# A change to a kernel

A Trainium2 kernel in raw Bass. Each change is traced through the code before it is run; then its result is given, and at the end why.

## The inputs

From the reference program:

~~~python
D_MODEL = 1024
BATCH = 1
SEQ = 512
DEPTH = 1
ATTN_WIDTH = D_MODEL // 2
ATTN_HEAD_DIM = 64
ATTN_QK_DIM = ATTN_HEAD_DIM // 2
ATTN_HEADS = ATTN_WIDTH // ATTN_HEAD_DIM
POOL_WIDTH = D_MODEL // 4
POOL_WINDOWS = (2, 4, 8, 16)
POOL_GROUPS = len(POOL_WINDOWS)
POOL_GROUP_DIM = POOL_WIDTH // POOL_GROUPS
CONV_WIDTH = D_MODEL // 4
CONV_GROUPS = 4
CONV_K = 3
MIX_WIDTH = ATTN_WIDTH + POOL_WIDTH + CONV_WIDTH
IN_WIDTH = 3 * ATTN_WIDTH + POOL_WIDTH + 3 * CONV_WIDTH
D_FF = ((8 * D_MODEL // 3 + 255) // 256) * 256
Q_BLOCK = 128
EPS = 1e-6
N_MEM = 256
BLOCK = 128
FOX_HEADS = 8
FOX_HD = 64
SWA_HEADS = 8
SWA_KV_HEADS = 2
SWA_HD = 64
WINDOW = 128
MEM_HEADS = 4
MEM_HD = 128
N_BRANCH = 3
PEER_HEADS = 8
N_KEYS = 128
N_EXPERTS = N_KEYS * N_KEYS
PEER_QD = 256
PEER_TOPK = 16
PEER_CHUNK = 128
NEG_INF = -1e30
FOX_W = FOX_HEADS * FOX_HD
SWA_W = SWA_HEADS * SWA_HD
SWA_KV_W = SWA_KV_HEADS * SWA_HD
MEM_W = MEM_HEADS * MEM_HD
_drawn_inputs = setup_inputs
def setup_inputs(seed=0):
    out = dict(first_inputs(seed))
    for name, value in second_inputs(seed + 1).items():
        if name != "x":
            out[name + "_2"] = value
    return out
def setup_inputs(seed=0):
    import zlib
    import numpy as np
    out = dict(_drawn_inputs(seed))
    spreads = {}
    factors = {'lambda_q1': 8.0,
     'lambda_k1': 8.0,
     'lambda_q2': 5.238,
     'lambda_k2': 8.0,
     'norm1_g_2': 5.862,
     'b_gate_2': 8.0,
     'fox_q_g_2': 8.0,
     'fox_k_g_2': 8.0,
     'swa_q_g_2': 8.0,
     'swa_k_g_2': 8.0,
     'swa_sinks_2': 37.2,
     'mem_norm_g_2': 8.0,
     'mem_q_g_2': 8.0,
     'mem_k_g_2': 8.0,
     'norm2_g_2': 40.035}
    for name, (base, spread) in spreads.items():
        noise = np.random.default_rng([zlib.crc32(name.encode()), seed]).standard_normal(out[name].shape)
        drawn = base * np.exp(spread * noise) if base else spread * noise
        out[name] = jnp.asarray(drawn.astype(out[name].dtype))
    for name, factor in factors.items():
        out[name] = (out[name] * factor).astype(out[name].dtype)
    return out
~~~

## The kernel

This version passes the check below. Parts that the changes do not touch are left out, as marked.

~~~python
from contextlib import ExitStack
import concourse.bass as bass
from concourse import mybir
P = 128
T = 512
QT = T // P
D = 1024
KD = D // P
DFF = 2816
FT = DFF // P
FFN_GROUPS = (8, 8, 6)
HEADS = 8
# ... lines 13 to 18 left out
KEYS = 128
TOPK = 16
# ... lines 21 to 27 left out
N_ADA = 6 * D // 256
# ... lines 29 to 32 left out
PAIRS = KEYS // 2
GT = 64
TD = T - P
GB = TD // GT
HOTS = 8
U_PICKS = 9
U_BLOCKS = ((8, 0), (8, 0), (8, 0), (8, 0), (8, 0), (4, 3))
assert HEADS + U_PICKS + sum(a + b for a, b in U_BLOCKS) == PAIRS and len(U_BLOCKS) == GB and GB % 2 == 0
# ... lines 41 to 48 stand in the diff
V_AHEAD = 3
F32 = mybir.dt.float32
F32R = mybir.dt.float32r
U32 = mybir.dt.uint32
I32 = mybir.dt.int32
ALU = mybir.AluOpType
# ... lines 55 to 65 left out
TABLES = [("ident", 128), ("mean_all", 128), ("mean_64", 128), ("mean_128", 128), ("distance", 896),
# ... lines 67 to 78 left out
    def take(self, sem, k=1):
        self.count[sem.name] = self.count.get(sem.name, 0) + k
        self.eng.wait_ge(sem, self.count[sem.name])
def build(nc, x_in, stream, cols_in, tables_in, mem_in, keys_in, u_rows, v_rows, out):
    g_dram = nc.dram_tensor("gates_dram", [GB, P, KEYS, GT], F32, kind="Internal").ap()
    gelu_dram = nc.dram_tensor("gelu_dram", [PAIRS, P, 2, TD], F32, kind="Internal").ap()
    with ExitStack() as ctx:
        def sb(name, shape, dt=F32):
            return ctx.enter_context(nc.sbuf_tensor(name, shape, dt))
        def sem(name):
            return ctx.enter_context(nc.semaphore(name))
        X = sb("X", [P, KD, T])
        with nc.sbuf_tensor("A_plain", [P, KD, T], F32) as A_plain:
            pass
        A_hi = sb("A_hi", [P, KD, T], F32R)
        with nc.sbuf_tensor("A_lo_plain", [P, KD, T], F32) as A_lo_plain:
            pass
        A_lo = sb("A_lo", [P, KD, T], F32R)
        with nc.sbuf_tensor("B_plain", [P, KD, T], F32) as B_plain:
            pass
        B_hi = sb("B_hi", [P, KD, T], F32R)
        with nc.sbuf_tensor("B_lo_plain", [P, KD, T], F32) as B_lo_plain:
# ... lines 101 to 103 left out
        with nc.sbuf_tensor("W_plain", [P, 4, SLAB], F32) as W_plain:
# ... lines 105 to 107 left out
        tab = sb("tab", [P, 512])
        ident_r = sb("ident_r", [P, P], F32R)
# ... lines 110 to 119 left out
        two_banks = [ctx.enter_context(nc.psum_tensor(f"banks{2 * i}", [P, 1024], F32)) for i in range(4)]
        bank = [two_banks[i // 2][:, 512 * (i % 2):512 * (i % 2) + 512] for i in range(8)]
# ... lines 122 to 131 left out
        ident, mean_all, mean_64, mean_128 = (tab[:, i * P:(i + 1) * P] for i in range(4))
# ... lines 133 to 135 left out
        S = [at(512 * i, 512) for i in range(8)]
# ... lines 137 to 156 left out
        keys = at(0, 16, KEYS)
# ... lines 158 to 162 left out
        rest_a = at(7168, 2, KEYS)
# ... lines 164 to 167 left out
        iota_psum = bank[0][:, 0:KEYS]
        iota16_psum = bank[0][:, KEYS:KEYS + TOPK]
        top_f = [bank[2 + q // 2][:, 256 * (q % 2):256 * (q % 2) + 256].rearrange("p (h s) -> p h s", h=HEADS)
                 for q in range(QT)]
        eq = at(8720, 2048)
        picks = at(10768, QT, 3, P)
# ... lines 174 to 184 stand in the diff
        gelu_out = B_plain[:, 0:4, :]
        u_got = [(B_lo_plain[:, 2 * i:2 * i + 2, :] if i < 4 else B_plain[:, 2 * i - 4:2 * i - 2, :])
                 .rearrange("p a b -> p (a b)") for i in range(U_GOT)]
        v_got = [at(8192 + D * i, D) for i in range(V_GOT)]
        v_first = (N_ADA + N_MID + PAIRS) % 2
        v_hi = [W_hi[:, v_first, :], W_hi[:, 1 - v_first, :], *(B_hi[:, 4 * i:4 * i + 4, :].rearrange("p a b -> p (a b)")
# ... lines 191 to 229 left out
        hot_ready, hot_used = sem("hot_ready"), sem("hot_used")
# ... lines 231 to 233 left out
        a_ready, gelu_ready, act_ready = sem("a_ready"), sem("gelu_ready"), sem("act_ready")
        act_hi_ready, act_lo_ready = sem("act_hi_ready"), sem("act_lo_ready")
        x_done, stored = sem("x_done"), sem("stored")
        index_ready = sem("index_ready")
        u_gathered, v_gathered = [sem(f"u_gathered{i}") for i in range(U_GOT)], [sem(f"v_gathered{i}") for i in range(V_GOT)]
# ... lines 239 to 244 stand in the diff
        NORMS = {
            "first": (X, T, lambda k: gs[:, 0, k:k + 1], lambda k: mod[:, k:k + 1], "A"),
            "ffn": (X, T, lambda k: gs[:, 1, k:k + 1], lambda k: mod[:, 24 + k:25 + k], "A"),
            "final": (X, T, lambda k: c_("g_final", k), None, None),
            "second": (X, T, lambda k: c_("g_norm1", k), None, "A"),
            "mem": (mem_t, MEM, lambda k: c_("g_mem", k), None, "B"),
            "peer": (X, T, lambda k: c_("g_norm2", k), None, "A"),
# ... lines 252 to 286 left out
        NORM_ORDER = ("first", "ffn", "final", "second", "mem", "peer")
# ... lines 288 to 295 left out
        c_rows = c_row.unsqueeze(1).to_broadcast([P, 2, D])
        ada_places = [at(4096 + SLAB * i, SLAB) for i in range(4)] + \
            [t[:, 4 * i:4 * i + 4, :].rearrange("p a b -> p (a b)") for t in (B_plain, B_lo_plain) for i in range(2)]
        c_psum = two_banks[0][:, :]
# ... lines 300 to 303 left out
        def _(sp):
            base = N_ADA + N_MID + PAIRS
            sp.dma_start(c_row, cols_in[:, N_COLS:N_COLS + D]).then_inc(c_loaded, 16)
# ... lines 307 to 332 left out
            def value_slab(s, j):
                slot = (base + j) % 2
                sp.wait_ge(slab_split, s + (j + base - N_ADA - 1))
                sp.dma_start(raw[:, slot, :], stream[s + (base + j), :, :]).then_inc(slab_loaded[slot], 16)
            def two_pairs(s, d):
# ... lines 338 to 340 left out
                else:
                    for j in range(2):
                        sp.wait_ge(g_stored[j], 8 * STORES * GB)
# ... lines 344 to 348 left out
                sp.dma_start(g_in[:, d, :].rearrange("p (q x) -> p q x", q=GB),
# ... lines 350 to 365 left out
        def _(pool):
# ... lines 367 to 376 left out
            def split(s, j, ada=N_ADA - ADA_FIRST):
                pool.wait_ge(slab_loaded[j], s * 8 + (8 * ada + 16))
                if not isinstance(s, int) or s >= 2:
                    pool.wait_ge(slab_used, s + (j - 1))
                def high(part):
                    cols = slice(PART * part, PART * part + PART)
                    pool.tensor_copy(W_hi[:, j, cols], raw[:, j, cols]).then_inc(slab_half, 1)
                def low(part):
                    cols = slice(PART * part, PART * part + PART)
# ... lines 386 to 388 left out
                pool.tensor_tensor(beat[:, :], zero[:, :], zero[:, :], ALU.add)
# ... lines 390 to 400 left out
            pool.wait_ge(c_ready, 2)
            for s in range(ADA_FIRST, N_ADA):
                pool.wait_ge(slab_loaded[s % 2], 8 * (s - s % 2 + ADA_LATER_AT - ADA_FIRST) + 16)
                w = ada_rows(raw[:, s % 2, :])
                pool.tensor_tensor(w, w, c_rows, ALU.mult).then_inc(ada_times_c, 1)
# ... lines 406 to 429 stand in the diff
                if N_MID + PAIRS + 2 <= s < n:
                    p = s - (N_MID + PAIRS)
                    pool.wait_ge(v_half, p - 1)
                    pool.tensor_tensor(v_lo[p % 4], raw[:, s % 2, :], v_hi[p % 4].bitcast(F32), ALU.subtract)\
                        .then_inc(slab_split, 1)
                k = V_GATHERS * (s - (N_MID + PAIRS + 1))
                for i in range(k + V_GATHERS * V_AHEAD if k else 0, min(SLOTS, k + V_GATHERS * (V_AHEAD + 1))):
                    gather(i, v_got, v_rows, v_gathered, v_added)
        @block.tensor
        def _(pe):
# ... lines 440 to 442 left out
            mm = pe.matmul
# ... lines 444 to 476 left out
            def product(to, pairs):
                n = len(pairs)
                for i, ((lh, ll), (rh, rl)) in enumerate(pairs):
                    mm(to, lh, rh, start=i == 0, stop=False)
                    mm(to, lh, rl, start=False, stop=False)
                    last = mm(to, ll, rh, start=False, stop=i == n - 1)
                return last
            def w_tile(slot, a, n=P):
                return W_hi[:, slot, a:a + n], W_lo[:, slot, a:a + n]
            def act_tile(which, k, a=0, n=T):
                hi, lo = (A_hi, A_lo) if which == "A" else (B_hi, B_lo)
                return hi[:, k, a:a + n], lo[:, k, a:a + n]
            def features_on_partitions(which, n_slabs, kts=KD, n=T, beside=iter(())):
                for _ in range(n_slabs):
                    slot = slab()
                    for m in range(2):
                        b = lin()
                        last = product(bank[b][:, 0:n], [(w_tile(slot, 256 * k + P * m), act_tile(which, k, 0, n))
# ... lines 495 to 497 left out
            def behind_split(which, ks=range(KD), waits=range(KD), n_slabs=1, stride=256, ahead=None):
# ... lines 499 to 501 left out
                for k in ks:
# ... lines 503 to 506 left out
                    for i, b in enumerate(banks):
                        lh, ll = w_tile(slots[i // per_slab], stride * k + P * (i % per_slab))
                        rh, rl = act_tile(which, k)
# ... lines 510 to 518 left out
            def tokens_on_partitions(which, n_slabs, blocks, first=0, width=256, beside=iter(())):
                for _ in range(n_slabs):
                    if width == 256:
                        slot = slab()
                    else:
                        slot = (N_ADA + at_["slab"] - 1) % 2
# ... lines 525 to 561 left out
            def head_norm(*names):
                def mean_of(g, mean, n):
                    take(square_ready)
                    b = work()
                    mm(bank[4 + b][:, 0:n], mean, S[g % 2][:, 0:n], start=True, stop=True).then_inc(work_ready[b], 1)
# ... lines 567 to 572 left out
            def attention(kind):
# ... lines 574 to 577 left out
                gate = {"signals": []}
                def scores(u):
                    h, q = us[u]
                    if kind == "fox" and q == 0:
                        b = work()
                        mm(bank[4 + b][:, :], ident[0:HEADS, h:h + 1].to_broadcast([HEADS, P]), c_heads,
                           start=True, stop=True, skip_group_check=True).then_inc(work_ready[b], 1)
                    for p in range(a["parts"]):
                        b = work()
                        w = P * (a["k1"](q) - a["k0"](q))
                        if kind == "diff":
                            rows = slice(64 * (h % 2) + 32 * p, 64 * (h % 2) + 32 * p + 32)
# ... lines 590 to 593 left out
                        last = mm(bank[4 + b][:, 0:w], a["q"](h, p)[:, P * q:P * q + P],
                                  a["k"](h, p)[:, P * a["k0"](q):P * a["k1"](q)], start=True, stop=kind != "fox",
                                  skip_group_check=True)
                        if kind == "fox":
                            last = mm(bank[4 + b][:, w - P:w], ident, causal, start=False, stop=True,
                                      skip_group_check=True)
# ... lines 600 to 631 left out
                        (lh, ll), (rh, rl) = w_tile(gate["slot"], 256 * k + P * (m % 2)), act_tile("A", k)
# ... lines 633 to 699 left out
            for n, g in enumerate(FFN_GROUPS):
# ... lines 701 to 703 left out
                features_on_partitions("A", g - (n == 0))
# ... lines 705 to 710 left out
            norm("second")
            stage()
            behind_split("A")
            stage()
            for br in BRANCHES:
                features_on_partitions("A", 1)
                if br == "fox":
                    b = lin()
                    lin_done(product(bank[b][0:HEADS, :], [((wf_hi[:, k, :], wf_lo[:, k, :]), act_tile("A", k))
                                                           for k in range(KD)]), b)
                    beside = head_norm("fox_q", "fox_k")
                    features_on_partitions("A", 2, beside=beside)
                    tokens_on_partitions("A", 2, QT, beside=beside)
                    stage()
                elif br == "swa":
                    beside = head_norm("swa_q", "swa_k")
                    features_on_partitions("A", 1, beside=beside)
                    slot = slab()
                    b = lin()
                    lin_done(product(bank[b][:, :], [(w_tile(slot, 256 * k), act_tile("A", k))
                                                     for k in range(KD)]), b)
                    next(beside)
                    tokens_on_partitions("A", 1, QT, first=P, width=P, beside=beside)
                else:
                    norm("mem")
                    features_on_partitions("A", 1)
# ... lines 737 to 746 left out
                slot = slab()
                for m in range(4):
                    b = lin()
                    last = product(bank[b][:, :], [(w_tile(slot, 512 * k + P * m), act_tile("B", k))
# ... lines 751 to 761 left out
            behind_split("A", n_slabs=1)
            stage()
            take(act_stage)
            def u_half(s, odd, j, before=N_MID, token=None):
                slot = (N_ADA + before + odd + (s if isinstance(s, int) else 0)) % 2
# ... lines 767 to 775 stand in the diff
                    if k == KD - 1:
                        last.then_inc(slab_used if j else a_ready, 1)
                    if token:
                        token(k)
            def u_slabs(first, n):
                for s in range(first, first + n):
                    for j in range(2):
                        u_half(s, 0, j)
            for h in range(HEADS):
                if h:
                    features_on_partitions("A", 1)
# ... lines 787 to 789 left out
                for q in range(QT):
                    b = work()
                    for half in range(2):
                        last = mm(bank[4 + b][:, KEYS * half:KEYS * half + KEYS],
                                  peer_q[:, h % 2, half, P * q:P * q + P], keys[:, 2 * h + half, :],
                                  start=True, stop=True)
                    last.then_inc(work_ready[b], 1)
                    if q in (1, 2):
                        u_half(h, 0, q - 1, before=at_["slab"] - h)
# ... lines 799 to 810 stand in the diff
                    last = pe.transpose(bank[6 + b][:, P * i:P * i + P], picks[:, q, i, :], ident)
                last.then_inc(turn_ready[b], 1)
# ... lines 813 to 824 stand in the diff
                            j = per_half * half + k // every
                            if j % 4 == 0:
                                pe.wait_ge(g_copied, t + (GT * q + j + 4))
                            pe.wait_ge(hot_ready, t + (GT * q + j + 1))
                            mm(bank[4 + j // 4 % 2][:, P * (j % 4):P * (j % 4) + P], hot[j % HOTS][0],
                               hot[j % HOTS][1], start=True, stop=True).then_inc(hot_used, 1)
                        u_half(s, first + half // 2, half % 2, token=token)
                u_slabs(first + with_tokens, between)
# ... lines 833 to 839 stand in the diff
                              skip_group_check=True)
                last.then_inc(x_rows_ready, 1)
            def outputs_of(s, i, final=False):
                pe.wait_ge(slab_split, s + (i + N_MID + PAIRS + 1))
                pe.wait_ge(act_lo_ready, s + (i + 1))
                def part(q, half, j):
                    to = two_banks[q][:, 512 * half:512 * half + 512]
                    lh, ll = act_tile("A", 2 * i + j, P * q, P)
                    cols = slice(D * j + 512 * half, D * j + 512 * half + 512)
                    rh, rl = v_hi[i][:, cols], v_lo[i][:, cols]
                    mm(to, lh, rh, start=False, stop=False, skip_group_check=True)
                    mm(to, ll, rh, start=False, stop=False, skip_group_check=True)
                    return mm(to, lh, rl, start=False, stop=final and j == 1, skip_group_check=True)
                if final:
                    for q in range(QT - 1):
                        for half in range(2):
                            for j in range(2):
                                last = part(q, half, j)
                        last.then_inc(block_done, 1)
                else:
                    for j in range(2):
                        for q in range(QT - 1):
                            for half in range(2):
                                last = part(q, half, j)
                    last.then_inc(slab_used, 1)
            with pe.Fori(0, PAIRS - 7, 4) as s:
# ... lines 866 to 870 left out
        def _(act):
# ... lines 872 to 878 left out
            def stage_end():
                act.drain().then_inc(act_stage, 1)
                take(dve_stage)
# ... lines 882 to 893 left out
            def copy_to(to, width=T, scale=1.0):
                tile(lambda b: act.activation(to, b[:, 0:width], ACT.Copy, scale=scale))
# ... lines 896 to 951 left out
            def attention(kind):
# ... lines 953 to 959 left out
                for u in range(len(us) + 3):
                    if u < len(us):
                        h, q = us[u]
                        w = P * (a["k1"](q) - a["k0"](q))
                        for p in range(a["parts"]):
# ... lines 965 to 973 left out
                            act.activation(p_place(kind, u, p, turn0)[:, 0:w], L_SLOTS[kind][i % places][:, 0:w],
                                           ACT.Exp, scale=-1.0, bias=small[:, 24 + i % places:25 + i % places],
                                           accum_out=small[:, 28 + i % 4:29 + i % 4]).then_inc(exp_ready, 1)
# ... lines 977 to 1004 left out
            def silu_of_c(n):
                if n > 1:
                    act.dma_start(c_row, cols_in[:, N_COLS:N_COLS + D]).then_inc(c_loaded, 16)
# ... lines 1008 to 1010 left out
            act.dma_start(tab[:, :], tables_in[:, 0:512]).then_inc(const_loaded, 16)
# ... lines 1012 to 1028 left out
            for i in range(4):
# ... lines 1030 to 1032 left out
                act.activation(B_hi[:, i, :], Qt[:, i, :], ACT.Copy).then_inc(hi_ready, 1)
# ... lines 1034 to 1042 left out
            for i in range(4):
                act.activation(A_hi[:, i, :], Kt[:, i, :], ACT.Copy).then_inc(hi_ready, 1)
# ... lines 1045 to 1067 left out
            for g in FFN_GROUPS:
                for i in range(g):
# ... lines 1070 to 1072 left out
                    act.activation(B_hi[:, i, :], S[2 + i % 2], ACT.Copy).then_inc(hi_ready, 1)
# ... lines 1074 to 1155 left out
            act.drain().then_inc(act_stage, 1)
# ... lines 1157 to 1162 left out
            act.drain().then_inc(act_stage, 1)
            def gelus(s, odd=0, tokens=None):
                p = (s + odd) % 2 if isinstance(s, int) else odd % 2
                out_ = gelu_out[:, 2 * p:2 * p + 2, :]
                for j in range(2):
                    if tokens:
                        tokens(j)
                    if j == 0:
                        act.wait_ge(a_ready, s + (odd + 1))
                        if not isinstance(s, int) or s >= 2:
                            act.wait_ge(gelu_stored[p], s * 8 + (odd - p) * 8)
# ... lines 1174 to 1183 stand in the diff
                    act.wait_ge(work_ready[n % 2], n // 2 + 1)
                for half in range(2):
                    copy_to(peer_q[:, h % 2, half, :])
                gelus(h)
            at_["work"] += QT * HEADS
            gelus(HEADS)
            take(small_ready)
            act.activation(eq[:, 512:1024], eq[:, 0:512], ACT.Exp).then_inc(small_done, 1)
# ... lines 1192 to 1201 stand in the diff
            stage_end()
            act.drain().then_inc(g_copied, 8)
            def store_gates(q, part):
                if part == 0:
                    act.wait_ge(g_copied, 8 + GT * (q + 1))
                e = KEYS // STORES
                act.dma_start(g_dram[q][:, e * part:e * part + e, :].rearrange("p e t -> p (e t)"),
                              g_stage[:, q % 2, GT * e * part:GT * e * part + GT * e])\
                    .then_inc(g_stored[q % 2], 16)
            first = U_AT
            for q, (with_tokens, between) in enumerate(U_BLOCKS):
                if q >= 2:
                    act.wait_ge(g_stored[q % 2], 16 * STORES * (q // 2))
                stage = g_stage[:, q % 2, :].rearrange("p (e t) -> p e t", t=GT)
                per_half = GT // (2 * with_tokens)
                def tokens(half):
                    for i in range(per_half // 4):
                        j = per_half * half + 4 * i
                        act.wait_ge(hot_used, GT * q + j + 4 + HOTS)
# ... lines 1221 to 1226 stand in the diff
                        per_slab = STORES // 4
                        for part in range(per_slab * s, min(STORES, per_slab * s + per_slab)):
                            store_gates(q - 1, part)
                for s in range(between):
                    for part in range(STORES // 2 * s, STORES // 2 * (s + 1) if s < 2 else 0):
                        store_gates(q, part)
                    gelus(first + with_tokens + s)
                first += with_tokens + between
            act.wait_ge(u_dotted, SLOTS)
            act.activation(dots, dots, ACT.Gelu).then_inc(dots_gelu, 1)
            def high(p):
# ... lines 1238 to 1241 left out
                act.activation(v_hi[p % 4], raw[:, slab % 2, :], ACT.Copy).then_inc(v_half, 1)
            def operand(p):
# ... lines 1244 to 1246 left out
                act.activation(A_hi[:, 2 * (p % 4):2 * (p % 4) + 2, 0:TD],
                               prod[p % 3].rearrange("p (i t) -> p i t", i=2), ACT.Copy).then_inc(act_hi_ready, 1)
# ... lines 1249 to 1256 left out
            act.wait_ge(v_added, SLOTS)
            act.activation(y_tok[:, QT - 1, 0:512], bank[6][:, :], ACT.Copy).then_inc(x_done, 1)
            for q in range(QT - 1):
                act.wait_ge(block_done, q + 1)
                act.wait_ge(x_done, 2 * q + 2)
                act.activation(y_tok[:, q, 0:512], bank[2 * q][:, :], ACT.Copy).then_inc(x_done, 1)
        @block.vector
        def _(dve):
# ... lines 1265 to 1271 left out
            def stage_end():
                dve.drain().then_inc(dve_stage, 1)
                take(act_stage)
# ... lines 1275 to 1291 left out
            def rest(k, source, to, first, n=T, followed=True):
                take(hi_ready)
                hi, lo = (A_hi, A_lo) if to == "A" else (B_hi, B_lo)
# ... lines 1295 to 1300 left out
            def norm(name, before=None):
# ... lines 1302 to 1305 left out
                hi, lo = (A_hi, A_lo) if to == "A" else (B_hi, B_lo)
# ... lines 1307 to 1311 left out
                for k in range(KD + 1):
                    if k < KD and to:
                        dve.scalar_tensor_tensor(out=bank[6 + k % 2][:, 0:n], in0=src[:, k, :], scalar=gain(k), in1=root,
                                                 op0=ALU.mult, op1=ALU.mult).then_inc(whole_ready, 1)
                    elif k < KD:
                        dve.scalar_tensor_tensor(out=src[:, k, :], in0=src[:, k, :], scalar=gain(k), in1=root,
                                                 op0=ALU.mult, op1=ALU.mult).then_inc(x_normed, 1)
# ... lines 1319 to 1332 left out
                dve.drain().then_inc(work_free[w % 2], 1)
# ... lines 1334 to 1346 left out
            def attention(kind):
# ... lines 1348 to 1351 left out
                def logits(u):
# ... lines 1353 to 1362 left out
                    for p in range(a["parts"]):
# ... lines 1364 to 1370 left out
                        first, times = 3.0e38, -1.0
# ... lines 1372 to 1375 left out
                        elif kind == "swa":
                            bias, first = swa_bias[:, h % 2, 256 - w:256], small[:, 48 + h:49 + h]
# ... lines 1378 to 1382 left out
                def normalise(u):
# ... lines 1384 to 1391 left out
                    sums = small[:, 28 + j % 4:28 + j % 4 + parts]
# ... lines 1393 to 1397 left out
                    if kind == "diff":
                        p1 = p_place(kind, u, 1, n0)
                        step(dve.tensor_scalar(p1, p1, inv[:, 1:2], small[:, 6:7], ALU.mult, ALU.mult))
                        dve.scalar_tensor_tensor(out=S[4 + u % 2], in0=p0, scalar=inv[:, 0:1], in1=p1,
                                                 op0=ALU.mult, op1=ALU.add).then_inc(p_ready, 1)
                    else:
                        dve.tensor_scalar(S[4 + u % 2][:, 0:w], p0[:, 0:w], inv, None, ALU.mult).then_inc(p_ready, 1)
# ... lines 1405 to 1415 left out
            for h in range(HEADS):
                rows = slice(64 * (h % 2), 64 * (h % 2) + 64)
                dve.memset(small[rows, 12 + h // 2:13 + h // 2], -(2.0 ** (h + 1)) * 32 ** -0.5)
            def first_modulations(*slabs):
                for s in slabs:
                    dve.wait_ge(ada_loaded[s], 16)
                    for m in range(2):
                        w = ada_places[s][:, D * m:D * m + D]
                        dve.scalar_tensor_tensor(out=w, in0=w, scalar=1.0, in1=c_psum, op0=ALU.mult, op1=ALU.mult,
                                                 accum_out=mod[:, 2 * s + m:2 * s + m + 1])
# ... lines 1426 to 1447 left out
            def first_modulation():
                first_modulations(ADA_FIRST - 1)
                step(dve.drain())
# ... lines 1451 to 1473 left out
            step(dve.drain())
            for i in range(2):
# ... lines 1476 to 1482 left out
                dve.tensor_tensor(y, y, b_gate_t[:, i, :], ALU.mult).then_inc(whole_ready, 1)
# ... lines 1484 to 1486 left out
            for g in range(2):
# ... lines 1488 to 1494 left out
                for r, sums in ((0, a), (1, b)):
                    rows = slice(64 * r, 64 * r + 64)
                    step(dve.tensor_tensor(S[g][rows, :], sums[rows, 8:8 + T], recip_cnt[g][rows, :], ALU.mult))
                    step(dve.tensor_tensor(S[g][rows, :], S[g][rows, :], u[rows, 8:8 + T], ALU.subtract))
            dve.drain().then_inc(diff_ready, 1)
            for g in range(2):
# ... lines 1501 to 1504 left out
                dve.drain().then_inc(whole_ready, 1)
# ... lines 1506 to 1522 left out
            for i in range(5):
                if i < 4:
                    take(root_spread)
                    o = Ot[:, i, :]
                    dve.scalar_tensor_tensor(out=o, in0=o, scalar=small[:, 8 + i:9 + i], in1=head_root(w % 2, i)[:, :],
                                             op0=ALU.mult, op1=ALU.mult).then_inc(whole_ready, 1)
                if i >= 1:
                    rest(i - 1, Ot[:, i - 1, :], "B", 0)
            dve.drain().then_inc(work_free[w % 2], 1)
# ... lines 1532 to 1559 left out
            for g in FFN_GROUPS:
                for i in range(g):
# ... lines 1562 to 1566 left out
                    dve.drain().then_inc(whole_ready, 1)
# ... lines 1568 to 1573 left out
            norm("second")
            stage_end()
            for br in BRANCHES:
                skip(4)
                if br == "fox":
                    n = at_["tile"]
                    tile(lambda b: dve.tensor_scalar(forget, b[0:HEADS, :], c_("b_forget")[0:HEADS, :], None, ALU.add))
                    dve.wait_ge(lin_free[n % 4], n // 4 + 1)
                    dve.scalar_tensor_tensor(out=forget_abs, in0=forget, scalar=-1.0, in1=forget,
                                             op0=ALU.mult, op1=ALU.min).then_inc(small_ready, 1)
# ... lines 1584 to 1586 left out
                    dve.tensor_tensor_scan(c_heads, forget_low, forget_ln, 0.0, ALU.add, ALU.subtract)
# ... lines 1588 to 1601 left out
                for i in range(4):
                    dve.drain().then_inc(whole_ready, 1)
                split(4, lambda i: o[:, i, :], "B")
                stage_end()
                for i in range(KD):
                    take(gate_ready)
                    n = at_["tile"]
                    if br == "fox":
                        tile(lambda b: dve.tensor_tensor(merged[:, i, :], gate_t[i], b[:, :], ALU.mult))
                    else:
                        tile(lambda b: dve.tensor_tensor(S[2], gate_t[i], b[:, :], ALU.mult))
                        dve.wait_ge(lin_free[n % 4], n // 4 + 1)
                        step(dve.tensor_tensor(merged[:, i, :], merged[:, i, :], S[2], ALU.add))
                stage_end()
            for i in range(KD):
                dve.drain().then_inc(whole_ready, 1)
# ... lines 1618 to 1622 left out
            dve.drain().then_inc(dve_stage, 1)
            take(act_stage, 2)
            def top16(sources, values, indices, rests):
# ... lines 1626 to 1629 left out
                    dve.max_index(i[:, 0:8], v[:, 0:8], s)
                for s, v, r in zip(sources, values, rests):
                    ins = dve.match_replace(r, v[:, 0:8], s, -3.0e38)
                step(ins)
                for v, r in zip(values, rests):
                    ins = dve.max(v[:, 8:16], r)
# ... lines 1636 to 1641 stand in the diff
                for q in range(QT):
                    b, n = work()
                    c = cand[:, q % 2, :]
                    first, second = (top_v[:, q, h, TOPK * i:TOPK * i + TOPK] for i in range(2))
                    second_psum = bank[4 + b][:, 2 * KEYS:2 * KEYS + TOPK]
                    top16([bank[4 + b][:, KEYS * i:KEYS * i + KEYS] for i in range(2)], [first, second],
                          [top_iu[:, q, h, TOPK * i:TOPK * i + TOPK] for i in range(2)],
                          [rest_a[:, i, :] for i in range(2)])
                    step(dve.tensor_copy(second_psum, second))
                    dve.tensor_tensor(c[:, 0:16], second_psum, first[:, 0:1].to_broadcast([P, TOPK]), ALU.add)
                    dve.tensor_tensor(c[:, 72:80], first[:, 8:16], second_psum[:, 0:1].to_broadcast([P, 8]), ALU.add)
                    dve.tensor_tensor(c[:, 16:72].rearrange("p (i j) -> p i j", i=7),
                                      first[:, 1:8].unsqueeze(2).to_broadcast([P, 7, 8]),
                                      second_psum[:, 0:8].unsqueeze(1).to_broadcast([P, 7, 8]),
                                      ALU.add).then_inc(work_free[b], 1)
# ... lines 1657 to 1661 left out
            dve.tensor_tensor(d, sv, sv[:, :, 0:1].to_broadcast([P, QT * HEADS, TOPK]), ALU.subtract)\
                .then_inc(small_ready, 1)
            iwu = iw.bitcast(U32)
# ... lines 1665 to 1667 left out
            dve.tensor_copy(iota_psum, iota)
# ... lines 1669 to 1675 left out
            dve.scalar_tensor_tensor(out=last_rows, in0=row, scalar=9.0, in1=place, op0=ALU.is_equal, op1=ALU.mult)
            dve.tensor_scalar(first_i, row, -1.0, 0.0, ALU.add, ALU.max)
            step(dve.tensor_scalar(eights, row, 1.0, 8.0, ALU.is_equal, ALU.mult))
            step(dve.tensor_tensor(first_j, place, eights, ALU.add))
            dve.tensor_tensor(sel[:, 0, :, :].rearrange("p q s -> p (q s)"), last_rows, first_i, ALU.add)
# ... lines 1681 to 1686 left out
            step(dve.tensor_reduce(gsum, ex, AX, ALU.add))
            step(dve.reciprocal(gsum, gsum))
            step(dve.tensor_tensor(picks[:, :, 2, :].rearrange("p q (h s) -> p q h s", h=HEADS),
                                   ex.rearrange("p (q h) s -> p q h s", q=QT),
                                   gsum.rearrange("p (q h) -> p q h", q=QT).unsqueeze(3)
                                   .to_broadcast([P, QT, HEADS, TOPK]), ALU.mult))
            for q in (QT - 1, *range(QT - 1)):
                for i in range(2):
                    step(dve.tensor_tensor(eq3, sel[:, i, q, :].unsqueeze(2).to_broadcast([P, P, TOPK]),
                                           iota16_psum.unsqueeze(1).to_broadcast([P, P, TOPK]), ALU.is_equal))
                    step(dve.tensor_tensor(eq4, eq4, top_f[q][:, :, TOPK * i:TOPK * i + TOPK].unsqueeze(2)
                                           .to_broadcast([P, HEADS, TOPK, TOPK]), ALU.mult))
                    step(dve.tensor_reduce(picks[:, q, i, :], eq3, AX, ALU.add))
                if q == QT - 1:
                    step(dve.scalar_tensor_tensor(out=dots, in0=picks[:, q, 0, :], scalar=float(KEYS), in1=picks[:, q, 1, :],
# ... lines 1702 to 1729 stand in the diff
                if p >= 3:
                    dve.wait_ge(act_lo_ready, p - 2)
                dve.tensor_tensor(prod[p % 3].rearrange("p (i q t) -> p i q t", i=2, q=GB),
                                  gelu_in[:, d, 2 * TD * j:2 * TD * j + 2 * TD].rearrange("p (i q t) -> p i q t", i=2, q=GB),
                                  g_in[:, d, :].rearrange("p (q i t) -> p i q t", i=4, q=GB)[:, 2 * j:2 * j + 2, :, :],
                                  ALU.mult).then_inc(act_ready, 1)
            def low_of(p):
                dve.wait_ge(act_hi_ready, p + 1)
                tiles = slice(2 * (p % 4), 2 * (p % 4) + 2)
                dve.tensor_tensor(A_lo[:, tiles, 0:TD], prod[p % 3].rearrange("p (i t) -> p i t", i=2),
                                  A_hi[:, tiles, 0:TD].bitcast(F32), ALU.subtract).then_inc(act_lo_ready, 1)
            def add_rows(p):
                for k in range(p * V_GATHERS, (p + 1) * V_GATHERS):
# ... lines 1743 to 1745 left out
                    dve.scalar_tensor_tensor(out=y_rows[:, :], in0=v_got[k % V_GOT], scalar=dots[:, k:k + 1],
                                             in1=y_rows[:, :], op0=ALU.mult, op1=ALU.add).then_inc(v_added, 1)
            dve.wait_ge(dots_gelu, 1)
            step(dve.tensor_tensor(dots, dots, gates, ALU.mult))
# ... lines 1750 to 1761 left out
            dve.wait_ge(v_added, SLOTS)
# ... lines 1763 to 1775 left out
def _stream(i):
    import numpy as np
    slabs = []
    def columns(w, first=0, last=None):
        for a in range(first, w.shape[1] if last is None else last, 256):
            slabs.append(_slab(w[:, a:a + 256]))
    ada = i["w_ada"][0].T.reshape(N_ADA, 2, P, D).transpose(0, 2, 1, 3).reshape(N_ADA, P, SLAB)
    slabs.extend(ada[:ADA_FIRST])
    w = i["w_in"][0]
    columns(w, 1536, 1792)
    columns(w, 2048, 2304)
    columns(w, 2304, 2560)
    columns(w, 1792, 2048)
    columns(w, 0, 1536)
    assert len(slabs) == ADA_FIRST + ADA_LATER_AT
    slabs.extend(ada[ADA_FIRST:])
    columns(i["w_out"][0])
# ... lines 1793 to 1825 left out
def _columns(i):
# ... lines 1827 to 1829 left out
    def rows(a):
# ... lines 1831 to 1882 left out
~~~

## The check

Each version is built for the chip and then run in the instruction-level simulator with its race detector on. The run must end, and the outputs must be finite and agree with the reference within bounds. A version can fail by a data race, a semaphore race, a deadlock, NaN or inf, wrong values, a read of memory that it has not written, or a refusal by the build. The simulator fills memory that was never written with NaN and refuses most reads of bytes that still belong to an earlier tile. The race detector takes semaphore waits and drains, with what follows from them, as order. Queue order serves between TensorE's matmuls and transposes, except in the row-tile case below; on another engine it does not order a compute instruction's write after an earlier compute instruction's read, whatever the distance. It also counts as data races, when nothing orders them, two engines on one PSUM bank and 32-partition quadrant, reads included; two matmuls from different row tiles of one tiling mode into one bank and quadrant; and two Pool instructions in which different Q7 cores both read or both write the same 16 partitions, the cores being counted from each operand's start partition. A wait on an engine's compute instruction covers its earlier compute instructions. Most reads of SBUF or PSUM bytes last written under another tensor's name are refused, padding included.

## Change 1, to the kernel above

~~~diff
--- before.py
+++ after.py
@@ -41,8 +41,17 @@
 U_AT = HEADS + U_PICKS
 HOT_AT = N_MID + U_AT
 SLOTS = 128
-DOTS, DOT_TOKENS = 2, 5
-assert SLOTS * DOT_TOKENS == (TD - GT) * DOTS
+XT = 32
+UT = TD - XT
+X_GROUPS = P // XT
+X_SLOTS = SLOTS // X_GROUPS
+U_SLOTS = SLOTS + X_SLOTS
+X_FROM = 2 * SLOTS + HOTS
+def dots_by(t):
+    if t <= 2 * SLOTS:
+        return t // 2
+    return SLOTS if t < X_FROM else min(U_SLOTS, SLOTS + (t - X_FROM) * X_SLOTS // (TD - GT - X_FROM))
+assert dots_by(TD - GT) == U_SLOTS and U_BLOCKS[-1][0] * 16 == GT == 2 * XT
 U_GOT, V_GOT = 6, 8
 STORES = 8
 V_GATHERS = SLOTS // PAIRS
@@ -174,11 +183,17 @@
         iw = at(2048, 2, QT * P)
         picks_t = at(16384, 3, TD)
         index, dots, gates = at(17536, P), at(17664, P), at(17792, P)
+        x_index, x_dots, x_numbers = tab[:, P:P + X_SLOTS], tab[:, P + 32:P + 32 + X_SLOTS], tab[:, 2 * P:3 * P]
+        x_spread = tab[0:XT, 3 * P:4 * P]
+        x_rows = [t[0:XT, 4:8, TD:T] for t in (A_plain, A_lo_plain)]
+        x_picked, x_gates = (bank[1][:, TD + 32 * i:TD + 32 * i + 32] for i in range(2))
+        x_back = bank[2][:, 0:XT]
+        gates_psum = bank[1]
         h_rows, y_rows = two_banks[1], two_banks[3]
         iota = at(17920, KEYS)
         hot_parts = at(17920, 4, 2, KEYS)
-        hot = [(hot_parts[:, j, 0, :], hot_parts[:, j, 1, :]) for j in range(4)] + \
-            [(A_plain[:, j, TD:T], A_lo_plain[:, j, TD:T]) for j in range(HOTS - 4)]
+        hot_four = [(hot_parts[:, :, 0, :], hot_parts[:, :, 1, :]), (A_plain[:, 0:4, TD:T], A_lo_plain[:, 0:4, TD:T])]
+        hot = [(first[:, j, :], second[:, j, :]) for first, second in hot_four for j in range(4)]
         g_stage = at(0, 2, KEYS * GT)
         gate_t = [(B_plain if i < 4 else B_lo_plain)[:, 4 + i % 4, :] for i in range(KD)]
         gelu_in, g_in, prod = at(0, 2, 4 * TD), at(4 * 2 * TD, 2, 4 * TD), [at(16 * TD, 2 * TD), at(18 * TD, 2 * TD), at(16384, 2 * TD)]
@@ -239,6 +254,9 @@
         u_dotted, v_added = sem("u_dotted"), sem("v_added")
         rows_ready = sem("rows_ready")
         dots_gelu = sem("dots_gelu")
+        ones_ready, x_index_ready, x_gelu = sem("ones_ready"), sem("x_index_ready"), sem("x_gelu")
+        x_rows_made, x_rows_copied = sem("x_rows_made"), sem("x_rows_copied")
+        x_act, x_turned = sem("x_act"), sem("x_turned")
         x_rows_ready = sem("x_rows_ready")
         block_done = sem("block_done")
         block = ctx.enter_context(nc.Block())
@@ -406,24 +424,26 @@
             with pool.Fori(ADA_LATER_AT, IN_PARTS - 1, 2) as s:
                 for j in range(2):
                     split(s, j)
-            def gather(k, got, rows, gathered, used):
+            def gather(k, got, rows, gathered, used, of=index):
                 n_got = len(got)
                 if k >= n_got:
                     pool.wait_ge(used, k + 1 - n_got)
                 pool.indirect_dma_start(got[k % n_got], None, rows,
-                                        bass.IndirectOffsetOnAxis(ap=index[:, k:k + 1].bitcast(U32), axis=0))\
+                                        bass.IndirectOffsetOnAxis(ap=of[:, k % SLOTS:k % SLOTS + 1].bitcast(U32), axis=0))\
                     .then_inc(gathered[k % n_got], 16)
             n_u = 0
             for s in range(IN_PARTS, N_MID + PAIRS + 2):
                 split_whole(s)
-                if s >= HOT_AT and n_u < SLOTS:
+                if s >= HOT_AT and n_u < U_SLOTS:
                     if s == HOT_AT:
                         pool.wait_ge(index_ready, 1)
-                    upto = min(SLOTS, (s - HOT_AT) * 8 * DOTS // DOT_TOKENS + U_GOT - 1)
+                    upto = min(U_SLOTS, dots_by(min((s - HOT_AT) * 8, TD - GT)) + U_GOT - 1)
                     for k in range(n_u, upto):
-                        gather(k, u_got, u_rows, u_gathered, u_dotted)
+                        if k == SLOTS:
+                            pool.wait_ge(x_index_ready, 1)
+                        gather(k, u_got, u_rows, u_gathered, u_dotted, index if k < SLOTS else x_index)
                     n_u = upto
-            assert n_u == SLOTS
+            assert n_u == U_SLOTS
             for i in range(2):
                 pool.wait_ge(g_stored[i], 8 * STORES * GB)
             for s in range(N_MID + PAIRS + 1, N_MID + 2 * PAIRS + 1):
@@ -767,9 +787,9 @@
                 pe.wait_ge(slab_split, s + (odd + before + 1))
                 if not isinstance(s, int) or s + odd > 0:
                     pe.wait_ge(gelu_ready, s * 2 + (2 * odd + j - 1))
-                to = bank[6 + j][:, 0:TD]
+                to = bank[6 + j][:, 0:UT]
                 for k in range(KD):
-                    (lh, ll), (rh, rl) = w_tile(slot, D * j + P * k), act_tile("A", k, 0, TD)
+                    (lh, ll), (rh, rl) = w_tile(slot, D * j + P * k), act_tile("A", k, 0, UT)
                     mm(to, lh, rh, start=k == 0, stop=False)
                     mm(to, lh, rl, start=False, stop=False)
                     last = mm(to, ll, rh, start=False, stop=k == KD - 1)
@@ -799,12 +819,22 @@
                 at_["slab"] += 1
             u_slabs(HEADS, U_PICKS)
             stage()
+            for g in range(X_GROUPS):
+                for to, of in ((x_picked, x_numbers), (x_gates, picks[:, QT - 2, 2, :])):
+                    mm(to[XT * g:XT * g + XT, :], ident[:, P - XT:P], of[:, X_SLOTS * g:X_SLOTS * g + X_SLOTS],
+                       start=True, stop=True, skip_group_check=True)
             for k in range(KD):
                 hi, lo = act_tile("A", k, TD, P)
                 to = h_rows[:, P * k:P * k + P]
                 mm(to, hi, ident_r[:, :], start=True, stop=False, skip_group_check=True)
                 last = mm(to, lo, ident_r[:, :], start=False, stop=True, skip_group_check=True)
             last.then_inc(rows_ready, 1)
+            for k in range(KD):
+                hi, lo = act_tile("A", k, UT, XT)
+                to = two_banks[2][0:XT, P * k:P * k + P]
+                mm(to, hi, ident_r[:, :], start=True, stop=False, skip_group_check=True)
+                last = mm(to, lo, ident_r[:, :], start=False, stop=True, skip_group_check=True)
+            last.then_inc(x_rows_made, 1)
             for q in range(QT - 1):
                 b = turn()
                 for i in range(3):
@@ -813,12 +843,30 @@
             stage()
             pe.drain().then_inc(hot_used, HOTS)
             first = U_AT
+            def rows_of_x():
+                pe.wait_ge(u_dotted, SLOTS)
+                pe.wait_ge(x_rows_copied, 2)
+                for half in range(2):
+                    last = mm(h_rows[:, 512 * half:512 * half + 512], x_spread, x_rows[half], start=True, stop=True,
+                              skip_group_check=True)
+                last.then_inc(rows_ready, 1)
+            def turn_x():
+                pe.wait_ge(x_act, 1)
+                for g in range(X_GROUPS):
+                    rows = slice(XT * g, XT * g + XT)
+                    last = mm(x_back[rows, :], x_dots[rows, :], ident[rows, rows], start=True, stop=True, skip_group_check=True)
+                last.then_inc(x_turned, 1)
             for q, (with_tokens, between) in enumerate(U_BLOCKS):
                 per_half = GT // (2 * with_tokens)
                 every = KD // per_half
-                with pe.Fori(0, with_tokens - 1, 2) as s:
+                if q == len(U_BLOCKS) - 2:
+                    rows_of_x()
+                with ExitStack() as loop:
+                  for s in range(0, with_tokens, 2) if q == len(U_BLOCKS) - 1 else [loop.enter_context(pe.Fori(0, with_tokens - 1, 2))]:
                     t = s * (2 * per_half)
                     for half in range(4):
+                        if half == 2 and isinstance(s, int) and s == 0:
+                            turn_x()
                         def token(k):
                             if k % every:
                                 return
@@ -833,7 +881,7 @@
                 first += with_tokens + between
             pe.wait_ge(g_copied, TD + 8)
             pe.wait_ge(gelu_ready, KEYS)
-            pe.wait_ge(u_dotted, SLOTS)
+            pe.wait_ge(u_dotted, U_SLOTS)
             for q in (QT - 1, *range(QT - 1)):
                 for m in range(KD):
                     last = mm(two_banks[q][:, P * m:P * m + P], X[:, m, P * q:P * q + P], ident, start=m % 4 == 0, stop=False,
@@ -1174,10 +1222,11 @@
                     else:
                         n = 2 * s + 2 + N_MID - HEADS if isinstance(s, int) and s < HEADS else s + (odd + 1 + N_MID)
                         act.wait_ge(slab_used, n)
-                    act.activation(out_[:, j, 0:TD], bank[6 + j][:, 0:TD], ACT.Gelu).then_inc(gelu_ready, 1)
+                    act.activation(out_[:, j, 0:UT], bank[6 + j][:, 0:UT], ACT.Gelu).then_inc(gelu_ready, 1)
                 act.wait_ge(gelu_ready, s * 2 + (2 * odd + 2))
                 act.dma_start(gelu_dram[s + odd, :, :, :], out_[:, :, 0:TD]).then_inc(gelu_stored[p], 16)
             w = at_["work"]
+            act.wait_ge(ones_ready, 1)
             for h in range(HEADS):
                 if h >= 2:
                     n = w + QT * (h - 1) - 1
@@ -1192,10 +1241,15 @@
             for s in range(HEADS + 1, HEADS + U_PICKS):
                 gelus(s)
             stage_end()
+            act.wait_ge(x_rows_made, 1)
+            for half in range(2):
+                act.activation(x_rows[half], two_banks[2][0:XT, 512 * half:512 * half + 512]
+                               .rearrange("p (a b) -> p a b", a=4), ACT.Copy).then_inc(x_rows_copied, 1)
             for q in range(QT - 1):
                 n = at_["turn"]
                 at_["turn"] += 1
                 act.wait_ge(turn_ready[n % 2], n // 2 + 1)
+                act.activation(gates_psum[:, P * q:P * q + P], bank[6 + n % 2][:, 2 * P:3 * P], ACT.Copy)
                 act.activation(picks_t[:, :, P * q:P * q + P],
                                bank[6 + n % 2][:, 0:3 * P].rearrange("p (i t) -> p i t", i=3), ACT.Copy)\
                     .then_inc(turn_free[n % 2], 1)
@@ -1221,6 +1275,9 @@
                         act.activation(stage[:, :, j:j + 4],
                                        bank[4 + j // 4 % 2][:, :].rearrange("p (t e) -> p e t", t=4), ACT.Copy)\
                             .then_inc(g_copied, 4)
+                if q == GB - 1:
+                    act.wait_ge(u_dotted, U_SLOTS)
+                    act.activation(x_dots, x_dots, ACT.Gelu).then_inc(x_gelu, 1)
                 for s in range(with_tokens):
                     gelus(first + s, tokens=lambda j: tokens(2 * s + j))
                     if q:
@@ -1636,6 +1693,8 @@
                 step(ins)
                 for v, i, r in zip(values, indices, rests):
                     ins = dve.max_index(i[:, 8:16], v[:, 8:16], r)
+            dve.memset(gelu_out[:, :, UT:TD], 1.0).then_inc(ones_ready, 1)
+            dve.tensor_copy(x_spread.rearrange("p (g t) -> p g t", t=XT), ident[0:XT, 0:XT].unsqueeze(1).to_broadcast([XT, X_GROUPS, XT]))
             top_iu, sum_iu = top_i.bitcast(U32), sum_i.bitcast(U32)
             for h in range(HEADS):
                 skip(2)
@@ -1702,28 +1761,46 @@
                                                   op0=ALU.mult, op1=ALU.add))
                     dve.tensor_copy(index.bitcast(U32), dots).then_inc(index_ready, 1)
                     dve.tensor_copy(gates, picks[:, q, 2, :])
-            stage_end()
-            stage_end()
-            def one_hot(t, j):
-                dve.wait_ge(hot_used, t + (j + 1))
-                e1, e2, gate = (picks_t[:, i, bass.ds(t + j, 1)] for i in range(3))
-                dve.tensor_scalar(hot[j][0], iota_psum, e1, None, ALU.is_equal)
-                dve.tensor_scalar(hot[j][1], iota_psum, e2, gate, ALU.is_equal, ALU.mult)\
-                    .then_inc(hot_ready, 1)
+                if q == QT - 2:
+                    dve.scalar_tensor_tensor(out=x_numbers, in0=picks[:, q, 0, :], scalar=float(KEYS), in1=picks[:, q, 1, :],
+                                             op0=ALU.mult, op1=ALU.add)
+            stage_end()
+            stage_end()
+            def one_hots(t, j, gates_of=gates_psum, first=0):
+                dve.wait_ge(hot_used, t + (4 * j + 4))
+                rows, columns = hot_four[j % 2]
+                tokens = bass.ds(t + 4 * j, 4)
+                all_keys = iota_psum.unsqueeze(1).to_broadcast([P, 4, KEYS])
+                dve.tensor_tensor(columns, all_keys, picks_t[:, 1, tokens].unsqueeze(2).to_broadcast([P, 4, KEYS]), ALU.is_equal)
+                dve.tensor_tensor(rows, all_keys, picks_t[:, 0, tokens].unsqueeze(2).to_broadcast([P, 4, KEYS]), ALU.is_equal)
+                dve.drain()
+                dve.tensor_tensor(columns, columns, gates_of[:, bass.ds(t + (4 * j - first), 4)].unsqueeze(2).to_broadcast([P, 4, KEYS]), ALU.mult)\
+                    .then_inc(hot_ready, 4)
             def dot(k):
                 dve.wait_ge(u_gathered[k % U_GOT], 16 * (k // U_GOT) + 16)
+                if k == SLOTS:
+                    dve.wait_ge(rows_ready, 2)
+                sums = dots[:, k:k + 1] if k < SLOTS else x_dots[:, k - SLOTS:k - SLOTS + 1]
                 dve.scalar_tensor_tensor(out=u_got[k % U_GOT], in0=u_got[k % U_GOT], scalar=1.0, in1=h_rows[:, :],
-                                         op0=ALU.mult, op1=ALU.mult, accum_out=dots[:, k:k + 1]).then_inc(u_dotted, 1)
+                                         op0=ALU.mult, op1=ALU.mult, accum_out=sums).then_inc(u_dotted, 1)
             dve.wait_ge(rows_ready, 1)
+            dve.tensor_copy(x_index.bitcast(U32), x_picked).then_inc(x_index_ready, 1)
             k = 0
-            for t in range(TD - GT):
-                one_hot(t - t % HOTS, t % HOTS)
-                if (t + 1) * DOTS // DOT_TOKENS > k:
+            for t in range(0, TD - GT, 4):
+                one_hots(t - t % HOTS, t % HOTS // 4)
+                while dots_by(t + 4) > k:
                     dot(k)
                     k += 1
-            with dve.Fori(TD - GT, TD - HOTS + 1, HOTS) as t:
-                for j in range(HOTS):
-                    one_hot(t, j)
+            for j in range(HOTS // 4):
+                one_hots(TD - GT, j)
+            dve.wait_ge(x_gelu, 1)
+            dve.tensor_tensor(x_dots, x_dots, x_gates, ALU.mult).then_inc(x_act, 1)
+            for first, last in ((TD - GT + HOTS, UT), (UT, TD)):
+                if first == UT:
+                    dve.wait_ge(x_turned, 1)
+                with dve.Fori(first, last - HOTS + 1, HOTS) as t:
+                    for j in range(HOTS // 4):
+                        one_hots(t, j, gates_psum if first < UT else x_back, 0 if first < UT else UT)
             def product_of(p):
                 d, j = p // 2 % 2, p % 2
                 dve.wait_ge(pair_loaded[d], 32 * (p // 4) + 32)
~~~

### Trace

1. Hunks in order.
- Constants: XT=32, UT=352, X_GROUPS=4, X_SLOTS=32, U_SLOTS=160, X_FROM=264, `dots_by`.
- Places: `x_index`, `x_dots`, `x_numbers`, `x_spread` in `tab`; `x_rows` in A_plain/A_lo_plain tiles 4:8, columns 384:512; `x_picked`, `x_gates`, `gates_psum` in bank 1; `x_back` in bank 2; `hot_four`.
- Seven semaphores.
- Pool: 160 gathers, the last 32 by `x_index`.
- PE: `u_half` N 384→352; new products; `rows_of_x`, `turn_x`; last block unrolled.
- ACT: narrower Gelu, `x_rows` copies, `gates_psum` copies, `x_gelu`.
- DVE: ones memset, `x_spread`, `x_numbers`, `one_hots` by four tokens, 160 dots, x gates.

2. Intended arithmetic. Tokens 352..383 leave the dense U product. `x_picked[32g+m, n]` = `of[96+m, 32g+n]`, since lhsT is `ident[:, P-XT:P]`. With q = QT-2 = 2 this is token 352+m, slot 32g+n. `x_spread[k, 32g+t]` = ident[k,t], so `rows_of_x` puts row t on partition 32g+t. `x_dots` then matches `x_gates` element by element. In `turn_x`, out[n,t] = x_dots[32g+t, n], placed at partition 32g+n: slot on partition, token on column, the layout of `picks_t`. The dense factor for these columns must be 1, and `dve.memset(gelu_out[:, :, UT:TD], 1.0)` supplies it. The values agree.

3. Do the ones survive? ACT writes `out_[:, j, 0:UT]`, and the store reads 0:TD. `u_got` 4 and 5 are B_plain tiles 4:8, while `gelu_out` is tiles 0:4. `act.wait_ge(ones_ready, 1)` precedes the first store. Nothing printed writes columns 352:384 of tiles 0:4 before the last gelu. The name is B_plain on both sides.

4. Is `tab` overwritten too early? mean_64 and mean_128 serve head norms, mean_all serves norms up to "peer". `x_spread` is written after `take(act_stage, 2)`, `x_numbers` at q=2, `x_index` and `x_dots` after two more stages. ident stays at columns 0:128. The left-out lines 1618 to 1622 lie before that take.

5. x_numbers and PE. The loop order is 3,0,1,2, so the write is last, and `stage_end` drains DVE; PE's `stage()` stands before the products. Its inputs follow `step`. Both x products go to one bank and quadrant with start=True: the second clears only bits, and nothing accumulates on the first. All have K=128, so no row tiles differ.

6. Bank 1 sharing. PE writes columns 384:448, ACT later writes 0:384. ACT waits `turn_ready`, whose matmuls follow the x products on PE, so the wait covers them. After these writes DVE first reads bank 1 at `tensor_copy(x_index..., x_picked)`, after the second `stage_end`, which takes ACT's drained stage. No two engines meet there.

7. Banks 4 and 5. PE writes `two_banks[2][0:XT]` after a stage, which closes DVE's top16 reads. ACT reads after `x_rows_made`. The hot products write these banks after the next stage. Does the ACT write to A tiles 4:8 overtake PE's reads? `x_rows_made` follows both loops reading columns 352:512. Later printed reads through A_hi/A_lo stop at column 384, so no foreign-name read follows.

8. `one_hots`, t=0, j=0: waits 4; `pe.drain().then_inc(hot_used, HOTS)` gives 8. t=8, j=0: waits 12, meaning four tokens used, exactly the former owners of slots 0..3. Middle t=200, j=1: waits 208, so 200 used; the slots held 196..199. Last t=376, j=1: waits 384, 376 used. `hot_ready` rises by 4 on the last instruction, after both tiles; PE's waits j+1 all fall inside that step. Read-after-write on `columns` is separated by `dve.drain()`. The next overwrite follows `hot_used`, hence PE, hence the multiply, so write-after-read is ordered.

9. Operand legality: the comparison takes PSUM iota and SBUF picks; the multiply takes SBUF columns and PSUM gates; the dot takes SBUF and PSUM; x_act likewise. The Trainium skill's PSUM page allows one tensor input from PSUM per Vector instruction, and each has one. Pool touches no PSUM.

10. Loop bounds. Unrolled t = 0..316, then 320 with j=0,1 (to 327), Fori 328,336,344 (to 351), Fori 352..376. All 384 tokens are covered. `x_back` index t-352 runs 0..31.

11. Gathers. n = s-HOT_AT. n=32: dots_by(256)=128, upto 133; gather 132 waits u_dotted 127. n=34: dots_by(272)=132, upto 137; gather 136 waits 131, which DVE reaches at t=268 needing 264 tokens used, slabs 0..32, all split already. n=39: dots_by(312)=155, upto 160; gather 159 waits 154, reached at t=308 with 304 tokens, slabs 0..37. The assertion n_u == 160 holds. `k % SLOTS` gives 0..31, inside `x_index`.

12. Deadlock around `rows_of_x`: PE stops at block 4 until u_dotted 128. DVE does dot 127 at t=252, needing hot_used 256, that is 248 tokens of the 256 PE has finished. Dot 128 comes at t=264 and waits `rows_ready` 2, which PE then gives; hot_used 268 needs 260 tokens used, the last four of them from block 4. It moves. Overwriting `h_rows` is safe because u_dotted 128 covers its readers.

13. Deadlock around x_gelu: ACT at q=5 waits u_dotted 160 before copying block 5. By then ACT has finished block 4, so slab 39 is split and the gathers can be issued; DVE's t=316 needs 312 tokens, already used. DVE issues 320..327, waits x_gelu, signals x_act. PE runs s=0 halves 0 and 1 (tokens 320..335), and `turn_x` waits x_act, earlier on DVE than token 328. Half 2 and 3 end at 351; DVE's second Fori waits x_turned, already passed. No cycle.

14. Row tiles. `turn_x` uses row tiles 32g, but output quadrants 32g differ, so no two share bank and quadrant. Against `rows_of_x` (K=32, bank 2) the order goes through rows_ready, the dots and x_act. The final `two_banks[1]` products follow PE's waits on hot_ready for DVE's reads of x_back. Starts 0/32/64/96 match what the Trainium skill's TensorE page permits.

15. The unrolled PE block: s = 0, 2 as int keeps slot parity; `s + odd > 0` is true; t = 0, 32. Other blocks enter Fori through ExitStack, left before `u_slabs`. One doubt remains: `x_rows[half]` is a [32,4,128] moving operand against a 2-D [128,512] output. Both have 512 columns, but no printed line shows the builder accepting that shape pair.

16. Weighing: no certain fault was found. The riskiest new access is `x_back` over the bytes of `h_rows`, closed by `pe.wait_ge(x_act, 1)` after all 160 dots. The remaining doubts are the 3-D moving operand and unseen lines. The forecast is a pass.

Verdict before the run: it passes the check (chance of passing: 77 in 100).

### Result

The version passed the check. It also gave the right result on a Trainium2 chip.

## Why change 1 passed

A near version failed with a data race:

~~~text
PsumBankConflict: PSUM bank conflict (core 0): DVE READ(banks0) and the earlier PE WRITE(banks0) both use PSUM bank 1, partitions 0-31, and nothing orders them: the earlier instruction is PE instruction #9164 and engine DVE is only synchronized with PE instructions through #9147.
Prior Instruction I-11377 :  PE Matmult wait:S[x_act]>=1 out=[dt.float32@banks0_set+960:[[1024, 32], [1, 32]]] in=[dt.float32@tab_set:[[512, 32], [1, 32]], dt.float32@tab_set+160:[[512, 32], [1, 32]]] start_tensor_calc=True stop_tensor_calc=True tile_size=(32, 32) tile_position=(0, 0) 
[cut]
~~~

From that version to this one (the hunks that bear on the fault; 2 others are left out):

~~~diff
--- before.py
+++ after.py
@@ -187,5 +187,6 @@
         x_spread = tab[0:XT, 3 * P:4 * P]
         x_rows = [t[0:XT, 4:8, TD:T] for t in (A_plain, A_lo_plain)]
-        x_picked, x_gates, x_back = (bank[1][:, TD + 32 * i:TD + 32 * i + 32] for i in range(3))
+        x_picked, x_gates = (bank[1][:, TD + 32 * i:TD + 32 * i + 32] for i in range(2))
+        x_back = bank[2][:, 0:XT]
         gates_psum = bank[1]
         h_rows, y_rows = two_banks[1], two_banks[3]
@@ -1279,7 +1280,4 @@
                     act.activation(x_dots, x_dots, ACT.Gelu).then_inc(x_gelu, 1)
                 for s in range(with_tokens):
-                    if q == GB - 1 and s == 1:
-                        act.wait_ge(x_turned, 1)
-                        act.activation(gates_psum[:, UT:TD], x_back, ACT.Copy).then_inc(x_gates_ready, 1)
                     gelus(first + s, tokens=lambda j: tokens(2 * s + j))
                     if q:
@@ -1777,5 +1775,5 @@
                 dve.tensor_tensor(rows, all_keys, picks_t[:, 0, tokens].unsqueeze(2).to_broadcast([P, 4, KEYS]), ALU.is_equal)
                 dve.drain()
-                dve.tensor_tensor(columns, columns, gates_psum[:, tokens].unsqueeze(2).to_broadcast([P, 4, KEYS]), ALU.mult)\
+                dve.tensor_tensor(columns, columns, gates_of[:, bass.ds(t + (4 * j - first), 4)].unsqueeze(2).to_broadcast([P, 4, KEYS]), ALU.mult)\
                     .then_inc(hot_ready, 4)
             def dot(k):
@@ -1800,8 +1798,8 @@
             for first, last in ((TD - GT + HOTS, UT), (UT, TD)):
                 if first == UT:
-                    dve.wait_ge(x_gates_ready, 1)
+                    dve.wait_ge(x_turned, 1)
                 with dve.Fori(first, last - HOTS + 1, HOTS) as t:
                     for j in range(HOTS // 4):
-                        one_hots(t, j)
+                        one_hots(t, j, gates_psum if first < UT else x_back, 0 if first < UT else UT)
             def product_of(p):
                 d, j = p // 2 % 2, p % 2
~~~

The weakest place is PE writing the turned x gates while DVE is still building one-hots. `turn_x` waits `x_act`, and straight after that signal DVE goes on to tokens 328 to 351, whose multiply reads `gates_psum`, bank 1. For tokens 336 to 343 nothing orders those reads with `turn_x`; from token 344 on, the wait on `hot_used` reaches matmuls that PE issues after it. What keeps it right is `x_back = bank[2][:, 0:XT]`: bank 2 was last read by DVE in the 160 dots, and `pe.wait_ge(x_act, 1)` puts the write after them. DVE's own reads of `x_back` follow `dve.wait_ge(x_turned, 1)`.

In the near version `x_back` was the third slice of bank 1. The message names the PE write that waits `x_act`, at `banks0_set+960`, which is bank 1, column 448. The DVE read is cut off; it is likely the `one_hots` multiply by `gates_psum`. Disjoint columns do not help: the message counts bank 1, partitions 0-31, and the Trainium skill's PSUM page says any two engines in one bank and quadrant collide, other addresses included. The near version also let ACT copy `x_back` into `gates_psum`; here the multiply takes `x_back` directly through `gates_of`, so that bank 1 write is gone.

The passing run and the chip run agree.

The trace in hindsight. Step 16 decided it: the write of `x_back` over `h_rows`, closed by `pe.wait_ge(x_act, 1)` after all 160 dots; steps 13 and 14 carry the order on to `x_turned` and the final products. Step 6 says of bank 1 "No two engines meet there", which holds, but no step remarks that DVE's `gates_psum` reads for tokens 336 to 343 may run beside `turn_x` and are safe only because the banks differ. The counts in steps 8 and 10 to 13 recount correctly.

Step 15's doubt, the 3-D moving operand `x_rows[half]` against a [128,512] output, is settled by the pass: the build accepts it and the values agree. Step 4 rested partly on left-out lines.

To carry over. When one engine gets a new small PSUM result in the middle of a pipelined loop, check by bank and quadrant, not by column, which other engine still reads that bank between the signal that starts the write and the wait that follows it.
